# A change to a kernel

A Trainium2 kernel in raw Bass. Each change is traced through the code before it is run; then its result is given, and at the end why.

## The inputs

From the reference program:

~~~python
D_MODEL = 2048
BATCH = 1
SEQ = 512
DEPTH = 1
HEAD_DIM = 128
ATTN_HEADS = 8
ATTN_KV_HEADS = 2
ATTN_WIDTH = ATTN_HEADS * HEAD_DIM
KV_WIDTH = ATTN_KV_HEADS * HEAD_DIM
DN_HEADS = 8
DN_KEY_DIM = 128
DN_VAL_DIM = 128
DN_KEY_WIDTH = DN_HEADS * DN_KEY_DIM
DN_VAL_WIDTH = DN_HEADS * DN_VAL_DIM
MIX_WIDTH = ATTN_WIDTH + DN_VAL_WIDTH
N_DIR = 2
DN_QKV_WIDTH = 2 * DN_KEY_WIDTH + DN_VAL_WIDTH
IN_WIDTH = ATTN_WIDTH + 2 * KV_WIDTH + DN_QKV_WIDTH + DN_VAL_WIDTH + 2 * N_DIR * DN_HEADS
SHORT_CONV = 3
FFN_CONV = 3
D_FF = 5632
GRID_W = 64
ROPE_THETA = 10000.0
Q_BLOCK = 128
DN_CHUNK = 64
NORM_EPS = 1e-6
N_MOD = 6
kernel_name = "hymba_axial_gqa_gated_deltanet_convffn_adaln"
_drawn_inputs = setup_inputs
def setup_inputs(seed: int = 0) -> dict:
    key = jax.random.key(seed)
    ks = jax.random.split(key, 17)
    f32 = jnp.float32
    nrm = lambda k_, shape, s: jax.random.normal(k_, shape, f32) * s
    x = jax.random.normal(ks[0], (BATCH, SEQ, D_MODEL), f32)
    c = jax.random.normal(ks[1], (BATCH, D_MODEL), f32)
    w_ada = nrm(ks[2], (DEPTH, D_MODEL, N_MOD * D_MODEL), D_MODEL ** -0.5)
    b_ada = nrm(ks[3], (DEPTH, N_MOD * D_MODEL), 0.02)
    w_in = nrm(ks[4], (DEPTH, D_MODEL, IN_WIDTH), D_MODEL ** -0.5)
    attn_q_norm = 1.0 + nrm(ks[5], (DEPTH, HEAD_DIM), 0.02)
    attn_k_norm = 1.0 + nrm(ks[6], (DEPTH, HEAD_DIM), 0.02)
    dn_conv_w = nrm(ks[7], (DEPTH, SHORT_CONV, DN_QKV_WIDTH), SHORT_CONV ** -0.5)
    dn_A_log = jnp.log(jax.random.uniform(ks[8], (DEPTH, N_DIR, DN_HEADS), f32, 1.0, 16.0))
    dt = jnp.exp(jax.random.uniform(ks[9], (DEPTH, N_DIR, DN_HEADS), f32,
                                    float(np.log(1e-3)), float(np.log(1e-1))))
    dn_dt_bias = dt + jnp.log(-jnp.expm1(-dt))
    dn_norm_w = 1.0 + nrm(ks[10], (DEPTH, DN_VAL_DIM), 0.02)
    w_out = nrm(ks[11], (DEPTH, MIX_WIDTH, D_MODEL), MIX_WIDTH ** -0.5)
    w_up = nrm(ks[12], (DEPTH, D_MODEL, 2 * D_FF), D_MODEL ** -0.5)
    w_ffn_conv = nrm(ks[13], (DEPTH, FFN_CONV, 2 * D_FF), FFN_CONV ** -0.5)
    b_ffn_conv = nrm(ks[14], (DEPTH, 2 * D_FF), 0.02)
    w_down = nrm(ks[15], (DEPTH, D_FF, D_MODEL), D_FF ** -0.5)
    final_norm = 1.0 + nrm(ks[16], (D_MODEL,), 0.02)
    return {"x": x, "c": c, "w_ada": w_ada, "b_ada": b_ada, "w_in": w_in,
            "attn_q_norm": attn_q_norm, "attn_k_norm": attn_k_norm, "dn_conv_w": dn_conv_w,
            "dn_A_log": dn_A_log, "dn_dt_bias": dn_dt_bias, "dn_norm_w": dn_norm_w,
            "w_out": w_out, "w_up": w_up, "w_ffn_conv": w_ffn_conv, "b_ffn_conv": b_ffn_conv,
            "w_down": w_down, "final_norm": final_norm}
def setup_inputs(seed=0):
    import zlib
    import numpy as np
    out = dict(_drawn_inputs(seed))
    spreads = {}
    factors = {'attn_q_norm': 8.0,
     'attn_k_norm': 8.0,
     'dn_norm_w': 7.012,
     'b_ffn_conv': 4.912,
     'final_norm': 2.906}
    for name, (base, spread) in spreads.items():
        noise = np.random.default_rng([zlib.crc32(name.encode()), seed]).standard_normal(out[name].shape)
        drawn = base * np.exp(spread * noise) if base else spread * noise
        out[name] = __import__('jax').numpy.asarray(drawn.astype(out[name].dtype))
    for name, factor in factors.items():
        out[name] = (out[name] * factor).astype(out[name].dtype)
    return out
~~~

## The kernel

This version passes the check below. Parts that the changes do not touch are left out, as marked.

~~~python
from contextlib import ExitStack
import concourse.bass as bass
from concourse import mybir
ALU = mybir.AluOpType
ACT = mybir.ActivationFunctionType
AX = mybir.AxisListType
F32 = mybir.dt.float32
F32R = mybir.dt.float32r
BF16 = mybir.dt.bfloat16
P = 128
S = 512
DM = 2048
KT = DM // P
NB = S // P
HEADS = 8
KV_HEADS = 2
DFF = 5632
FT = DFF // P
CHUNKS = 4
FC = FT // CHUNKS
EPS = 1e-6
LOG_EXP = "natural_log_exp_and_others"
BIG = 1e30
UK = 8
# ... lines 25 to 29 left out
C_ID, C_ONE, C_EPS, C_ROT = 0, 128, 256, 258
# ... lines 31 to 41 left out
V_CONV = 115
V_FCONV = V_CONV + 72
V_FB = V_FCONV + 264
V_N = V_FB + 88
# ... lines 46 to 55 left out
    for d, (upto, after) in enumerate(((p <= f, p > f), (p >= f, p < f))):
# ... lines 57 to 78 left out
        self.sem, self.per = sem, per
    def after(self, i, k=None):
        return self.sem, i * self.per + (self.per if k is None else k)
def build(nc, A, out):
    ctx = ExitStack()
    with ctx:
        def sb(name, shape, dt=F32, where=ctx):
            return where.enter_context(nc.sbuf_tensor(name, shape, dt))
        def sem(name):
            return ctx.enter_context(nc.semaphore(name))
        def signal(name, per=1):
            return Signal(sem(name), per)
        act_hi = sb("act_hi", [P, KT, S], F32R)
# ... lines 92 to 96 left out
        act_lo = sb("act_lo", [P, KT, S], F32R)
        raw = [sb(f"raw{i}", [P, UK, P]) for i in range(2)]
        w_hi = [sb(f"w_hi{i}", [P, UK, P], F32R) for i in range(2)]
        w_lo = [sb(f"w_lo{i}", [P, UK, P], F32R) for i in range(2)]
        cst = sb("cst_sb", [P, C_N])
        col = sb("col", [P, V_N])
# ... lines 103 to 165 left out
        mh_hi = sb("mh_hi", [P, FC, S], F32R, mlp)
        mh_lo = sb("mh_lo", [P, FC, S], F32R, mlp)
        rstd = sb("rstd", [P, S], F32, mlp)
        gp = sb("gp", [P, 2, S + 2], F32, mlp)
        sb("after_gp", [P, 120], F32, mlp)
        cv = sb("cv", [P, 2, S], F32, mlp)
        prod = sb("prod", [P, S], F32, mlp)
        hn2 = sb("hn2", [P, 2, S], F32, mlp)
        hT = sb("hT", [P, KT, S], F32, mlp)
        sqacc = sb("sqacc", [P, S], F32, mlp)
        sq = sb("sq", [P, S], F32, mlp)
# ... lines 177 to 183 left out
        mhf_hi = mh_hi[:].rearrange("p t n -> p (t n)")
        mhf_lo = mh_lo[:].rearrange("p t n -> p (t n)")
        pw = [ctx.enter_context(nc.psum_tensor(f"pw{i}", [P, S], F32)) for i in range(2)]
        pdt = ctx.enter_context(nc.psum_tensor("pd", [P, 6, S], F32))
        pd = [pdt[:, i, :] for i in range(6)]
# ... lines 189 to 194 left out
        first_bank = [pw[0][:], pw[1][:], pd[0], pd[1], pd[2], pd[3]]
        summed_rows = [k for k in range(KT) if k not in TURNED_ROWS]
        def first_steps(j, k):
            return len(summed_rows) * j + summed_rows.index(k) + 1
        def first_turns(j, k):
            return len(TURNED_ROWS) * j + TURNED_ROWS.index(k) + 1
# ... lines 201 to 211 left out
        ones = cst[:, C_ONE:C_ONE + P]
# ... lines 213 to 215 left out
        w_in, w_out, w_up, w_down = A["w_in"][0], A["w_out"][0], A["w_up"][0], A["w_down"][0]
        HEAD0 = 8
        OUT0 = HEAD0 + 10 * HEADS
        MLP0 = OUT0 + 2 * KT
        MLP_PER = 4 * FC + 2 * KT
        raw_in = [sem(f"raw_in{i}") for i in range(2)]
        hi_made = signal("hi_made")
        lo_made = signal("lo_made")
        unit_used = signal("unit_used")
        tile_taken = signal("tile_taken")
        out_taken = signal("out_taken")
        up_taken = signal("up_taken")
        consts_in, x_loaded, rows_in, c_in = sem("consts_in"), sem("x_loaded"), sem("rows_in"), sem("c_in")
# ... lines 229 to 235 stand in the diff
        first_sum, first_out = signal("first_sum"), signal("first_out")
        ada_step = signal("ada_step", KT)
        ada_sum = signal("ada_sum")
        ada_out = signal("ada_out")
        block = ctx.enter_context(nc.Block())
        conv_step = signal("conv_step", 9)
        gcur_made = signal("gcur_made")
        gu_made = signal("gu_made", 2)
# ... lines 244 to 313 left out
        sq_made, sq_added = signal("sq_made", KT), signal("sq_added", KT)
        ssum, rstd_step, scale2_made = signal("ssum"), signal("rstd_step", 2), signal("scale2_made")
        sqacc_step = signal("sqacc_step")
        h2_step, h2_hi, h2_lo = signal("h2_step", KT), signal("h2_hi", KT), signal("h2_lo", KT)
        sqacc_again = signal("sqacc_again")
        fconv_step = signal("fconv_step", 6)
        fsilu, fprod = signal("fsilu"), signal("fprod")
        mh_hi_made, mh_lo_made = signal("mh_hi_made"), signal("mh_lo_made")
# ... lines 322 to 324 left out
        TAPS = 3
        @block.sync
        def _(sp):
            sp.dma_start(cst[:, 0:C_FIRST], A["shape_constants"][:, 0:C_FIRST]).then_inc(consts_in, 16)
            sp.dma_start(rows[0:16, 5, :], A["c"].rearrange("o (n p) -> (o n) p", p=P)).then_inc(c_in, 16)
            for b in range(NB):
                sp.dma_start(x_in[:, b, :], A["x"][0, b * P:(b + 1) * P, :]).then_inc(x_loaded, 16)
            sp.dma_start(cst[:, C_FIRST:C_N], A["shape_constants"][:, C_FIRST:C_N]).then_inc(more_in, 16)
            sp.dma_start(wba, w_in[:, COL_BA:COL_BA + 32].rearrange("(k p) n -> p k n", p=P)).then_inc(ba_in, 16)
            def load(slot, u, src, n_k, first=False):
                if not first:
                    sp.wait_ge(lo_made.sem, u - 1)
                sp.dma_start(raw[slot][:, 0:n_k, :], src.rearrange("(k p) n -> p k n", p=P)).then_inc(raw_in[slot], 16)
            def tile(u, w, column, first=False):
                for j in range(2):
                    load(j, u + j, w[j * UK * P:(j + 1) * UK * P, bass.ds(column, P)], UK, first)
            def first_unit(u):
                rows_of = lambda k0, k1: w_in[k0 * P:k1 * P, :]
                if u >= 9 and u % 3 != 1:
                    k0 = 12 if u == 9 else 14
                    src, dst = rows_of(k0, k0 + 2)[:, COL_KA:COL_KA + 4 * P], raw[u % 2][:].rearrange("p (k t) n -> p k (t n)", t=4)
                elif u < 9 and u % 3 < 2:
                    c0 = (COL_KA, COL_VA)[u % 3]
                    src, dst = rows_of(4 * (u // 3), 4 * (u // 3) + 4)[:, c0:c0 + 2 * P], \
                        raw[u % 2][:].rearrange("p (k t) n -> p k (t n)", t=2)
                else:
                    src, dst = rows_of(4 * (u // 3), 4 * (u // 3) + 4), None
                if u >= 2:
                    sp.wait_ge(lo_made.sem, u - 1)
                if dst is not None:
                    sp.dma_start(dst, src.rearrange("(k p) n -> p k n", p=P)).then_inc(raw_in[u % 2], 16)
                    return
                by_tile = raw[u % 2][:].rearrange("p (k t) n -> p k t n", t=2)
                for t, (c0, landed) in enumerate(((COL_K, raw_in[u % 2]), (COL_Q, q_in))):
                    sp.dma_start(by_tile[:, :, t, :], src[:, c0:c0 + P].rearrange("(k p) n -> p k n", p=P)).then_inc(landed, 16)
            for u in range(12):
                first_unit(u)
            for t, c0 in ((2, COL_V), (3, COL_QA), (4, COL_Z)):
                tile(HEAD0 + 2 * t, w_in, c0)
            with sp.Fori(2, HEADS + 1) as after:
                for t, c0 in enumerate((COL_K, COL_Q, COL_V, COL_QA, COL_Z)):
                    tile(HEAD0 - 10 + 10 * after + 2 * t, w_in, after * P + (c0 - P))
            out_rows = w_out.rearrange("(k g p) n -> g p k n", g=2, p=P)
            for g in range(2):
                with sp.Fori(0, KT // 2) as i:
# ... lines 370 to 383 stand in the diff
            for b in range(NB):
                for i, scaled in enumerate((scaled_v, scaled_a)):
                    sp.wait_ge(scaled.sem, b + 1)
                    sp.dma_start(out[0, b * P:(b + 1) * P, i * half:(i + 1) * half], otok[:, b, i * half:(i + 1) * half]) \
                        .then_inc(stored, 16)
            sp.wait_ge(stored, 2 * 16 * NB)
        def at(t, i, width=S):
            return t[:, bass.ds(i * width, width)]
        @block.gpsimd
        def _(pool):
            for j, (k0, k1) in enumerate(PIECES):
                for k in range(KT):
                    slot, landed, _ = first_slot(j, k)
# ... lines 397 to 402 left out
                    pool.dma_start(slot.rearrange("p (s n) -> p s n", s=2), rows_k[:, :, k0 * P:k1 * P]).then_inc(landed, 16)
# ... lines 404 to 406 left out
            def ada_load(h, k, first=False):
                if not (first and k < 2):
                    pool.wait_ge(ada_step.sem, h * KT + k - 1)
                pool.dma_start(ada_w[k % 2][:], A["w_ada"][0, k * P:(k + 1) * P, bass.ds((4 + h) * ADA_W, ADA_W)]) \
                    .then_inc(ada_in[k % 2], 16)
            def head(h, first=False):
                loads = {0: (2,), 1: (3,), 2: (4,), 3: (5, 6), 4: (7, 8), 5: (9, 10), 6: (11, 12, 13, 14, 15)}
                ada_load(h, 0, first)
                ada_load(h, 1, first)
                for n in range(LEVELS):
# ... lines 417 to 423 left out
                    nc.gpsimd.tensor_tensor(LTm, CT, mask, ALU.mult).then_inc(lm_made.sem, 1)
# ... lines 425 to 436 left out
        def _(act):
# ... lines 438 to 450 left out
            def split(q, slot, ahead=True):
                act.wait_ge(raw_in[slot], 16 * (q + 1))
                if ahead:
                    act.wait_ge(unit_used.sem, 2 * q + slot - 1)
                nc.scalar.activation(w_hi[slot][:], raw[slot][:], ACT.Copy).then_inc(hi_made.sem, 1)
            def evacuate(h, t, first=False):
                act.wait_ge(unit_used.sem, HEAD0 + 10 * h + 2 * t + 2)
# ... lines 458 to 463 left out
                nc.scalar.activation(dst, pw[t % 2][:], ACT.Copy).then_inc(tile_taken.sem, 1)
            act.wait_ge(*c_sum.after(0))
            nc.scalar.activation(cond[:], pd[3][:, 0:KT], ACT.Silu).then_inc(cond_made.sem, 1)
            nc.scalar.preload_act_table_set(LOG_EXP)
            act.wait_ge(*gate_row_sum.after(0))
            nc.scalar.activation(gates[:, 0, :], pd[2][:, 0:16], ACT.Copy).then_inc(gates_made.sem, 1)
# ... lines 470 to 477 left out
            nc.scalar.activation(nrm[:, 1, :], nrm[:, 0, :], ACT.Ln, scale=1.0 / DM, bias=eps1).then_inc(x_rstd.sem, 1)
# ... lines 479 to 486 left out
            for m in range(KT):
                act.wait_ge(*xt_sum.after(0, m + 1))
                nc.scalar.activation(x_feat[:, m, :], pd[m % 4], ACT.Copy).then_inc(x_turned.sem, 1)
# ... lines 490 to 492 left out
            for j, (k0, k1) in enumerate(PIECES):
                act.wait_ge(*first_out.after(j))
                for m in range(k0, k1):
                    nc.scalar.activation(act_hi[:, m, :], x_feat[:, m, :], ACT.Identity, scale=mod[:, 16 + m:17 + m],
                                         bias=mod[:, m:m + 1]).then_inc(hn_hi.sem, 1)
                    if m >= 2:
                        act.wait_ge(*hn_lo.after(0, m - 1))
                    nc.scalar.activation(hn_tmp[m % 2], x_feat[:, m, :], ACT.Identity, scale=mod[:, 16 + m:17 + m],
                                         bias=mod[:, m:m + 1]).then_inc(hn_full.sem, 1)
# ... lines 502 to 556 left out
            def head(h, first=False, out=False):
# ... lines 558 to 573 left out
                nc.scalar.activation(sqa, at(mixedf, h), ACT.Square).then_inc(sq_done.sem, 1)
                nc.scalar.activation(at(mixedf, HEADS + h), at(mixedf, HEADS + h), ACT.Silu).then_inc(silu_done.sem, 1)
                for part in (0, 1, 2):
                    act.wait_ge(*conv_step.after(h, 3 * (part + 1)))
                    nc.scalar.activation(act3[:, part, :], act3[:, part, :], ACT.Silu).then_inc(silu_done.sem, 1)
                    if part < 2:
                        act.wait_ge(*silu_done.after(h, part + 2))
                        nc.scalar.activation(tmp[:, part, :], act3[:, part, :], ACT.Square).then_inc(sq_done.sem, 1)
# ... lines 582 to 587 left out
                for i, (bank, scale, eps) in enumerate(((3, 1.0, eps1), (5, float(P), eps128), (2, 1.0 / P, eps1))):
                    act.wait_ge(*ss_sum.after(h, i + 1))
                    nc.scalar.activation(rstds[i], pd[bank], ACT.Ln, scale=scale, bias=eps).then_inc(ln_done.sem, 1)
# ... lines 591 to 600 left out
                for i, (to, bank) in enumerate(((ktf, pd[2]), (vtf, pd[0]))):
                    act.wait_ge(*tr_sum.after(h, i + 1))
                    nc.scalar.activation(to, bank, ACT.Copy).then_inc(tok_done.sem, 1)
# ... lines 604 to 607 left out
                def turned(b):
                    act.wait_ge(*pt_sum.after(h, b + 1))
                    nc.scalar.activation(PT[:, :, b * P:(b + 1) * P], blocks(pd[0]), ACT.Copy).then_inc(pt_taken.sem, 1)
                def level(n):
# ... lines 612 to 617 left out
                    nc.scalar.activation(Zf, zb, ACT.Copy).then_inc(z_taken.sem, 1)
# ... lines 619 to 642 left out
                nc.scalar.activation(two(TT), pd23, ACT.Copy).then_inc(tt_taken.sem, 1)
                def new_value(c):
                    nc.scalar.activation(vh[:, 0, :], pd[0][:, c * P:(c + 1) * P], ACT.Copy).then_inc(vf_made.sem, 1)
# ... lines 646 to 648 left out
                nc.scalar.activation(two(WT[:]), pd23, ACT.Copy).then_inc(wt_taken.sem, 1)
# ... lines 650 to 660 left out
                nc.scalar.activation(tmp[:, 1, :], pd[2], ACT.Ln, scale=1.0 / P, bias=eps1).then_inc(onorm.sem, 1)
                act.wait_ge(*onorm.after(h, 2))
                nc.scalar.activation(tmp[:, 1, :], tmp[:, 1, :], ACT.Exp, scale=-0.5).then_inc(onorm.sem, 1)
            head(0, first=True)
            with act.Fori(1, HEADS - 1) as h:
# ... lines 666 to 671 left out
            for m in range(10, KT):
                split((OUT0 + m + 1) // 2, (m + 1) % 2)
                for t in range(3 * (m - 10), min(3 * (m - 9), KT)):
                    act.wait_ge(*x2_sum.after(0, t + 1))
                    nc.scalar.activation(hT[:, t, :], pd[t % 6], ACT.Copy).then_inc(x2_taken.sem, 1)
                take_sum(m)
            def square(m):
                act.wait_ge(out_taken.sem, m + 1)
# ... lines 680 to 689 stand in the diff
                act.wait_ge(*rstd_step.after(i, 1))
                nc.scalar.activation(rstd[:], rstd[:], ACT.Exp, scale=-0.5).then_inc(rstd_step.sem, 1)
            inverse_rms(0)
            act.wait_ge(out_taken.sem, KT)
            nc.scalar.activation(gp[:, :, 0:1], cst[:, C_ZERO:C_ZERO + 2].unsqueeze(2), ACT.Copy).then_inc(up_taken.sem, 1)
            nc.scalar.activation(gp[:, :, S + 1:S + 2], cst[:, C_ZERO:C_ZERO + 2].unsqueeze(2), ACT.Copy).then_inc(up_taken.sem, 1)
            for m in range(KT):
# ... lines 697 to 705 stand in the diff
                        act.wait_ge(unit_used.sem, 2 * pair + 2 * part + 2)
                        act.wait_ge(fconv_step.sem, 6 * n + 3 * part + 3)
                        nc.scalar.activation(gp[:, part, 1:S + 1], pw[part][:], ACT.Copy).then_inc(up_taken.sem, 1)
                    split(pair + 1, 0)
                    up(0)
                    split(pair + 1, 1)
                    act.wait_ge(fconv_step.sem, 6 * n + 9)
                    nc.scalar.activation(cv[:, 0, :], cv[:, 0, :], ACT.Silu).then_inc(fsilu.sem, 1)
                    split(pair + 2, 0)
                    up(1)
                    split(pair + 2, 1)
                    act.wait_ge(*fprod.after(n))
                    act.wait_ge(unit_used.sem, 2 * base)
                    nc.scalar.activation(at(mhf_hi, f), prod[:], ACT.Copy).then_inc(mh_hi_made.sem, 1)
                def down(m, j=None):
                    split(base + 2 * FC + m + 1, 0)
# ... lines 722 to 732 stand in the diff
                        for j in range(2):
                            down(2 * i + j, j)
                else:
                    with act.Fori(0, KT) as m:
                        down(m)
            def turned(m, j):
# ... lines 739 to 745 stand in the diff
                turned(KT - 2 + j, j)
            act.wait_ge(*ssum.after(1))
            nc.scalar.activation(nrm[:, 1, :], pd[0][:, 0:NB], ACT.Ln, scale=1.0 / DM, bias=eps1).then_inc(rstd_step.sem, 1)
            act.wait_ge(*rstd_step.after(1, 1))
            nc.scalar.activation(nrm[:, 2, :], nrm[:, 1, :], ACT.Exp, scale=-0.5).then_inc(rstd_step.sem, 1)
            act.wait_ge(*rstd_step.after(1))
            act.wait_ge(fin_taken.sem, KT)
            for b in range(NB):
# ... lines 754 to 756 left out
        def _(dve):
            V = nc.vector
            def low(q, slot):
                dve.wait_ge(hi_made.sem, 2 * q + slot + 1)
                V.tensor_tensor(w_lo[slot][:], raw[slot][:], w_hi[slot][:].bitcast(F32), ALU.subtract).then_inc(lo_made.sem, 1)
            def first_add(j, k):
                acc = first_accumulator(j)
                n = first_steps(j, k)
                w, landed, value = first_slot(j, k)
                dve.wait_ge(landed, value)
                if k == 0:
# ... lines 768 to 771 left out
                    V.tensor_scalar(acc, w, cond[:, k:k + 1], None, ALU.mult).then_inc(first_step.sem, 1)
                else:
                    dve.wait_ge(first_step.sem, n - 1)
                    V.scalar_tensor_tensor(acc, w, cond[:, k:k + 1], acc, ALU.mult, ALU.add).then_inc(first_step.sem, 1)
            def first_columns(j):
# ... lines 777 to 779 left out
                V.tensor_tensor(mod[:, k0:k1], pd[5][:, 0:n], col[:, V_BADA + k0:V_BADA + k1], ALU.add)
                V.scalar_tensor_tensor(mod[:, 16 + k0:16 + k1], pd[5][:, n:2 * n], 1.0, col[:, V_BADA + 16 + k0:V_BADA + 16 + k1],
                                       ALU.add, ALU.add).then_inc(first_out.sem, 1)
            def ada_one(h, k):
                w = ada_w[k % 2][:]
                dve.wait_ge(ada_in[k % 2], 16 * (8 * h + k // 2 + 1))
                if k == 0:
                    V.tensor_scalar(ada_acc[:], w, cond[:, k:k + 1], None, ALU.mult).then_inc(ada_step.sem, 1)
                else:
                    dve.wait_ge(ada_step.sem, KT * h + k)
                    V.scalar_tensor_tensor(ada_acc[:], w, cond[:, k:k + 1], ada_acc[:], ALU.mult, ALU.add).then_inc(ada_step.sem, 1)
            def ada_columns(h):
                dve.wait_ge(*ada_sum.after(h))
                V.tensor_tensor(at(mod, h + 4, 8), pd[5][:, 0:8], at(col, h + 4, 8), ALU.add).then_inc(ada_out.sem, 1)
            def normed(m):
                dve.wait_ge(*hn_hi.after(0, m + 1))
                dve.wait_ge(*hn_full.after(0, m + 1))
                V.tensor_tensor(act_lo[:, m, :], hn_tmp[m % 2], act_hi[:, m, :].bitcast(F32), ALU.subtract).then_inc(hn_lo.sem, 1)
            dve.wait_ge(*cond_made.after(0))
            lows = ({12: 0, 14: 1}, {6: 2, 10: 3, 14: 4}, {6: 5, 10: 6, 14: 7}, {8: 8, 12: 9, 14: 10}, {12: 11})
            for j, (k0, k1) in enumerate(PIECES):
                for k in summed_rows:
                    first_add(j, k)
                    if j == 0 and k == 6:
                        dve.wait_ge(*cols_sum.after(0))
                        V.tensor_copy(col[:, 0:443], pd[0][:, 0:443]).then_inc(cols_made.sem, 1)
                        V.tensor_copy(col[:, 443:V_N], pd[1][:, 0:V_N - 443]).then_inc(cols_made.sem, 1)
                    if k in lows[j]:
                        low(lows[j][k] // 2, lows[j][k] % 2)
                    if j == 1 and k == 13:
                        dve.wait_ge(*ba_split.after(0, 1))
                        V.tensor_tensor(wba_lo[:], wba, wba_hi[:].bitcast(F32), ALU.subtract).then_inc(ba_split.sem, 1)
# ... lines 812 to 830 left out
            V.scalar_tensor_tensor(flat(1), t_x, 0.0, log_x, ALU.max, ALU.add).then_inc(gate_v.sem, 1)
            dve.wait_ge(*gate_v.after(0, 3))
            V.scalar_tensor_tensor(four(flat(1)), four(flat(1)), -1.0, gates[:, 1, :].unsqueeze(1).broadcast_to([P, NB, 16]),
                                   ALU.mult, ALU.mult).then_inc(gate_v.sem, 1)
            V.scalar_tensor_tensor(t_b, t_b, 0.0, log_b, ALU.min, ALU.subtract).then_inc(gate_v.sem, 1)
# ... lines 836 to 839 left out
            def kv_rotated(g):
                dve.wait_ge(*kv_rot.after(g))
                V.tensor_tensor(rotsin, pd[1], sinT, ALU.mult).then_inc(kv_step.sem, 1)
                V.tensor_tensor(ka[:, g, :], ka[:, g, :], cosT, ALU.mult).then_inc(kv_step.sem, 1)
                dve.wait_ge(*kv_step.after(g, 3))
                V.tensor_tensor(ka[:, g, :], ka[:, g, :], rotsin, ALU.add).then_inc(kv_step.sem, 1)
# ... lines 846 to 869 left out
            def head(h, first=False, out=False):
# ... lines 871 to 941 left out
                def level(n):
                    dve.wait_ge(*a_sum.after(h, n))
                    for d in range(2):
                        part = alternate(Tf[d], 1 << n)[:, :, d]
# ... lines 946 to 983 left out
                V.tensor_tensor(EG[:], EG[:], both(act3[:, 1, :]), ALU.mult).then_inc(qd_made.sem, 1)
# ... lines 985 to 987 left out
                V.tensor_scalar(at(mixedf, h), pd[1], 1.0, None, ALU.mult).then_inc(av_taken.sem, 1)
                spread = ktok[:].unsqueeze(1).broadcast_to([P, 2, NB, P])
                dve.wait_ge(*tok_done.after(h, 1))
                V.tensor_tensor(kg, spread, factor(3), ALU.mult).then_inc(kg_made.sem, 1)
                V.tensor_tensor(kd, spread, factor(2), ALU.mult).then_inc(kd_made.sem, 1)
                s(7)
                ada_next(11)
                for c in range(NB):
# ... lines 996 to 1002 left out
                    for d in range(2):
                        if c < NB - 1:
# ... lines 1005 to 1008 left out
                            else:
                                dve.wait_ge(*state_made.after(h, 2 * (c - 1) + d + 1))
                                V.scalar_tensor_tensor(st[:, d, :], st[:, d, :], glast[:, d, cc:cc + 1], pd[2 + d][:, 0:P],
                                                       ALU.mult, ALU.add).then_inc(state_made.sem, 1)
# ... lines 1013 to 1016 left out
                V.scalar_tensor_tensor(act3[:, 1, :], pd[4], col[:, V_DNW:V_DNW + 1], tmp[:, 1, :],
                                       ALU.mult, ALU.mult).then_inc(mix_step.sem, 1)
                dve.wait_ge(*mix_step.after(h, 1))
                V.tensor_tensor(at(mixedf, HEADS + h), act3[:, 1, :], at(mixedf, HEADS + h), ALU.mult).then_inc(mix_step.sem, 1)
            head(0, first=True)
            with dve.Fori(1, HEADS - 1) as h:
# ... lines 1023 to 1027 left out
            V.tensor_scalar(mod[:, 64:80], mod[:, 64:80], 1.0, None, ALU.add).then_inc(scale2_made.sem, 1)
            dve.wait_ge(*mx_lo.after(0))
            V.memset(sqacc[:], 0.0).then_inc(sqacc_step.sem, 1)
            def residual(unit_end, m, bank, gate):
                dve.wait_ge(unit_used.sem, unit_end)
                V.scalar_tensor_tensor(at(hTf, m), bank, mod[:, bass.ds(gate + m, 1)], at(hTf, m), ALU.mult, ALU.add) \
                    .then_inc(out_taken.sem, 1)
            def add_square(m):
                dve.wait_ge(sq_made.sem, m + 1)
                dve.wait_ge(sqacc_step.sem, 1 + m)
                V.tensor_tensor(sqacc[:], sqacc[:], sq[:], ALU.add).then_inc(sqacc_step.sem, 1)
            def add_sum(t):
                dve.wait_ge(*x2_taken.after(0, t + 1))
                dve.wait_ge(sums_taken.sem, t + 1)
                V.scalar_tensor_tensor(hT[:, t, :], sums[t], mod[:, 32 + t:33 + t], hT[:, t, :], ALU.mult, ALU.add) \
                    .then_inc(sums_added.sem, 1)
            for m in range(10, KT):
                low((OUT0 + m + 1) // 2, (m + 1) % 2)
                for t in range(max(0, 3 * (m - 11)), 3 * (m - 10)):
                    if t < 12:
                        add_sum(t)
            low((OUT0 + KT) // 2, 1)
# ... lines 1050 to 1061 stand in the diff
                dve.wait_ge(*h2_hi.after(0, m + 1))
                V.scalar_tensor_tensor(act_lo[:, m, :], hn2[:, m % 2, :], mod[:, 48 + m:49 + m], act_hi[:, m, :].bitcast(F32),
                                       ALU.add, ALU.subtract).then_inc(h2_lo.sem, 1)
            for m in range(KT):
                if m >= 2:
                    dve.wait_ge(*h2_lo.after(0, m - 1))
                V.scalar_tensor_tensor(hn2[:, m % 2, :], hT[:, m, :], mod[:, 64 + m:65 + m], rstd[:], ALU.mult, ALU.mult) \
# ... lines 1069 to 1124 stand in the diff
            chunk(CHUNKS - 1, last=True)
            dve.wait_ge(*rstd_step.after(1))
            dve.wait_ge(fin_taken.sem, KT)
            for b in range(NB):
                left = otok[:, b, 0:DM // 2]
                V.tensor_scalar(left, left, nrm[:, 2, b:b + 1], None, ALU.mult).then_inc(scaled_v.sem, 1)
        @block.tensor
        def _(pe):
            M, TR = pe.matmul, pe.transpose
            def out_part(g, q, slot, ks):
                if ks[0] == 0:
                    pe.wait_ge(lo_made.sem, 2 * q + slot + 1)
                for k in ks:
                    t = OUT_TILES[g][k]
                    M(pw[slot][:], w_hi[slot][:, k, :], act_hi[:, t, :], start=k == 0, stop=False)
                    M(pw[slot][:], w_hi[slot][:, k, :], act_lo[:, t, :], start=False, stop=False)
                    ins = M(pw[slot][:], w_lo[slot][:, k, :], act_hi[:, t, :], start=False, stop=k == UK - 1)
                if ks[-1] == UK - 1:
                    ins.then_inc(unit_used.sem, 1)
            def part(q, slot, ks, bank, n_k=UK, k0=None, hi=act_hi, lo=act_lo, ready=None):
                k0 = slot * UK if k0 is None else k0
                ks = range(n_k) if ks is None else ks
                if ks[0] == 0:
                    pe.wait_ge(lo_made.sem, 2 * q + slot + 1)
                for k in ks:
                    if ready:
                        pe.wait_ge(*ready(k0 + k))
                    first, last = slot == 0 and k == 0, slot == 1 and k == n_k - 1
                    M(bank, w_hi[slot][:, k, :], hi[:, k0 + k, :], start=first, stop=False)
                    M(bank, w_hi[slot][:, k, :], lo[:, k0 + k, :], start=False, stop=False)
                    ins = M(bank, w_lo[slot][:, k, :], hi[:, k0 + k, :], start=False, stop=last)
                if ks[-1] == n_k - 1:
                    ins.then_inc(unit_used.sem, 1)
# ... lines 1158 to 1170 left out
            def whole(q, bank, n_k=(UK, UK), hi=act_hi, lo=act_lo, ready=None):
                part(q, 0, None, bank, n_k=n_k[0], k0=0, hi=hi, lo=lo, ready=ready)
                part(q, 1, None, bank, n_k=n_k[1], k0=n_k[0], hi=hi, lo=lo, ready=ready)
# ... lines 1174 to 1184 left out
            M(pd[2][:, 0:32], ones[0:1, :], arow, start=True, stop=True).then_inc(gate_row_sum.sem, 1)
# ... lines 1186 to 1196 left out
            def first_turned(j, k):
                w, landed, value = first_slot(j, k)
                pe.wait_ge(landed, value)
# ... lines 1200 to 1219 left out
            def first_unit(u, k0, k1, end=True):
                if k0 % 4 == 0 or u % 3 != 1:
                    pe.wait_ge(lo_made.sem, u + 1)
                s = u % 2
                tiles = (0, 1, 2, 3) if u in (9, 11) else ((0, 1), (2, 3), (4, 5))[u % 3 if u < 9 else 2]
                base = 4 * (u // 3) if u not in (9, 11) else k0
# ... lines 1226 to 1305 left out
            def head(h, g, first=False, out=False):
# ... lines 1307 to 1445 left out
                for c in range(NB):
                    at_block = (c, NB - 1 - c)
                    if c:
# ... lines 1449 to 1452 left out
                        for d, cc in enumerate(at_block):
                            M(blk(pd[4], cc), st[:, d, :], blk(EG[:, d, :], cc), start=False, stop=True, skip_group_check=True)
                    for d, cc in enumerate(at_block):
                        pe.wait_ge(*new_made[d].after(h, c + 1))
                        if c < NB - 1:
                            M(pd[2 + d][:, 0:P], kd[:, d, cc, :], vh[:, d, :], start=True, stop=True).then_inc(s_sum.sem, 1)
                    for d, cc in enumerate(at_block):
                        ins = M(blk(pd[4], cc), vh[:, d, :], DD[:, d, cc, :], start=c == 0 and d == 0, stop=True,
# ... lines 1461 to 1465 left out
                M(pd[2], ones, tmp[:, 0, :], start=True, stop=True).then_inc(sso_sum.sem, 1)
            head(0, 0, first=True)
            with pe.Fori(1, HEADS // 2) as h:
                head(h, 0)
            with pe.Fori(HEADS // 2, HEADS - 1) as h:
# ... lines 1471 to 1473 left out
            for m in range(10, KT):
                pe.wait_ge(sums_taken.sem, m - 1)
                out_part(0, (OUT0 + m) // 2, m % 2, range(UK))
# ... lines 1477 to 1482 left out
                    for b in range(NB):
                        ins = TR(pd[t % 6][:, b * P:(b + 1) * P], xs[:, t % X_SLOTS, b, :], ident)
                    ins.then_inc(x2_sum.sem, 1)
            pe.wait_ge(*mx_lo.after(0))
            for m in range(2):
                pe.wait_ge(sums_taken.sem, KT - 1 + m)
                out_part(1, (OUT0 + KT) // 2, m, range(UK))
            with pe.Fori(1, KT // 2) as i:
# ... lines 1491 to 1506 stand in the diff
                    pe.wait_ge(out_taken.sem, KT * (c + 1) + m - 1)
                    pe.wait_ge(mh_lo_made.sem, FC * c + 6)
# ... lines 1509 to 1515 stand in the diff
                    down(0, 0)
                    down(1, 1)
                with pe.Fori(1 if last else 0, KT // 2) as i:
                    for j in range(2):
                        down(2 * i + j, j)
                        if last:
                            turn_back(2 * i + j - 2, j)
            chunk(0, first=True)
            with pe.Fori(1, CHUNKS - 1) as c:
                chunk(c)
            chunk(CHUNKS - 1, last=True)
# ... lines 1527 to 1533 stand in the diff
_INS = ["x", "c", "w_ada", "b_ada", "w_in", "attn_q_norm", "attn_k_norm", "dn_conv_w", "dn_A_log", "dn_dt_bias",
        "dn_norm_w", "w_out", "w_up", "w_ffn_conv", "b_ffn_conv", "w_down", "final_norm"]
def kernel(**inputs):
    import numpy as np
    import concourse.bacc as bacc
    from concourse.bass_utils import run_bass_kernel_spmd
    nc = bacc.Bacc("TRN2", target_bir_lowering=False, num_devices=1)
# ... lines 1541 to 1551 left out
~~~

## The check

Each version is built for the chip and then run in the instruction-level simulator with its race detector on. The run must end, and the outputs must be finite and agree with the reference within bounds. A version can fail by a data race, a semaphore race, a deadlock, NaN or inf, wrong values, a read of memory that it has not written, or a refusal by the build. The simulator fills memory that was never written with NaN and refuses most reads of bytes that still belong to an earlier tile.

## Change 1, to the kernel above

~~~diff
--- before.py
+++ after.py
@@ -229,7 +229,7 @@
         x2_in, stored, ba_in, small_in = [sem(f"x2_in{i}") for i in range(X_SLOTS)], sem("stored"), sem("ba_in"), sem("small_in")
         lvl_in = [sem(f"lvl_in{i}") for i in range(2)]
         ada_in = [sem(f"ada_in{i}") for i in range(2)]
-        q_in = sem("q_in")
+        q_in, up_in = sem("q_in"), [sem(f"up_in{i}") for i in range(2)]
         summed_in = [sem(f"summed_in{i}") for i in range(len(summed_slots))]
         turned_in = [sem(f"turned_in{i}") for i in range(2)]
         first_step, first_gemv = signal("first_step"), signal("first_gemv")
@@ -370,14 +370,23 @@
                     for j in range(2):
                         sp.wait_ge(lo_made.sem, OUT0 + KT * g - 1 + 2 * i + j)
                         sp.dma_start(raw[j][:], out_rows[g][:, :, bass.ds((2 * i + j) * P, P)]).then_inc(raw_in[j], 16)
-            with sp.Fori(0, CHUNKS) as c:
-                with sp.Fori(0, FC) as f:
+            def chunk(c, first=0):
+                with sp.Fori(first, FC) as f:
                     for part in range(2):
                         tile(MLP0 + MLP_PER * c + 4 * f + 2 * part, w_up, part * DFF + (c * FC + f) * P)
                 with sp.Fori(0, KT) as m:
                     u = MLP0 + MLP_PER * c + 4 * FC + 2 * m
                     for j, (k0, n_k) in enumerate(((0, 6), (6, FC - 6))):
                         load(j, u + j, w_down[bass.ds((c * FC + k0) * P, n_k * P), bass.ds(m * P, P)], n_k)
+            for i in range(4):
+                sp.wait_ge(lo_made.sem, MLP0 + i - 1)
+                by_tile = raw[i % 2][:].rearrange("p (k t) n -> p k t n", t=2)
+                for t, landed in enumerate((raw_in[i % 2], up_in[i % 2])):
+                    rows_i = w_up[4 * i * P:4 * (i + 1) * P, t * DFF:t * DFF + P]
+                    sp.dma_start(by_tile[:, :, t, :], rows_i.rearrange("(k p) n -> p k n", p=P)).then_inc(landed, 16)
+            chunk(0, first=1)
+            with sp.Fori(1, CHUNKS) as c:
+                chunk(c)
             for j in range(2):
                 load(j, MLP0 + CHUNKS * MLP_PER + j, w_down[0:UK * P, 0:P], UK)
             half = DM // 2
@@ -680,10 +689,14 @@
                 act.wait_ge(sqacc_step.sem, 1 + m)
                 nc.scalar.activation(sq[:], at(hTf, m), ACT.Square).then_inc(sq_made.sem, 1)
             split((OUT0 + KT) // 2, 1)
-            with act.Fori(0, KT // 2) as i:
+            with act.Fori(0, KT // 2 - 1) as i:
                 for j in range(2):
                     split((OUT0 + KT) // 2 + i + 1, j)
                     square(2 * i + j)
+            for j in range(2):
+                act.wait_ge(up_in[j], 16)
+                split(MLP0 // 2, j)
+                square(KT - 2 + j)
             def inverse_rms(i):
                 act.wait_ge(*ssum.after(i))
                 nc.scalar.activation(rstd[:], pd[0], ACT.Ln, scale=1.0 / DM, bias=eps1).then_inc(rstd_step.sem, 1)
@@ -697,9 +710,24 @@
                 act.wait_ge(*h2_step.after(0, m + 1))
                 nc.scalar.activation(act_hi[:, m, :], hn2[:, m % 2, :], ACT.Identity, bias=mod[:, 48 + m:49 + m]) \
                     .then_inc(h2_hi.sem, 1)
-            def chunk(c, last=False):
+                if m in (6, 10):
+                    act.wait_ge(up_in[(6, 10).index(m)], 32)
+                    split(MLP0 // 2 + 1, (6, 10).index(m))
+            def first_up(part):
+                act.wait_ge(unit_used.sem, MLP0 + 4)
+                act.wait_ge(fconv_step.sem, 3 * part + 3)
+                nc.scalar.activation(gp[:, part, 1:S + 1], pw[part][:], ACT.Copy).then_inc(up_taken.sem, 1)
+            split(MLP0 // 2 + 2, 0)
+            first_up(0)
+            first_up(1)
+            split(MLP0 // 2 + 2, 1)
+            act.wait_ge(fconv_step.sem, 9)
+            nc.scalar.activation(cv[:, 0, :], cv[:, 0, :], ACT.Silu).then_inc(fsilu.sem, 1)
+            act.wait_ge(*fprod.after(0))
+            nc.scalar.activation(mh_hi[:, 0, :], prod[:], ACT.Copy).then_inc(mh_hi_made.sem, 1)
+            def chunk(c, first=0, last=False):
                 base = MLP0 // 2 + MLP_PER // 2 * c
-                with act.Fori(0, FC) as f:
+                with act.Fori(first, FC) as f:
                     n = FC * c + f
                     pair = base + 2 * f
                     def up(part):
@@ -722,11 +750,12 @@
                     split(base + 2 * FC + m + 1, 1)
                     if last:
                         act.wait_ge(out_taken.sem, KT * CHUNKS + m + 1)
-                        act.wait_ge(sqacc_step.sem, KT + 1 + m)
+                        act.wait_ge(sqacc_step.sem, KT + m)
                         nc.scalar.activation(sq[:], at(hTf, m), ACT.Square).then_inc(sq_made.sem, 1)
                         if j is not None:
                             turned(m - 2, j)
                 if last:
+                    nc.scalar.preload_act_table_set(LOG_EXP)
                     down(0)
                     down(1)
                     with act.Fori(1, KT // 2) as i:
@@ -739,7 +768,8 @@
                 act.wait_ge(fin_sum.sem, m + 1)
                 nc.scalar.activation(otok[:, :, bass.ds(m * P, P)], pd[1 + j].rearrange("p (b n) -> p b n", n=P), ACT.Copy) \
                     .then_inc(fin_taken.sem, 1)
-            with act.Fori(0, CHUNKS - 1) as c:
+            chunk(0, first=1)
+            with act.Fori(1, CHUNKS - 1) as c:
                 chunk(c)
             chunk(CHUNKS - 1, last=True)
             for j in range(2):
@@ -1050,12 +1080,17 @@
             for t in range(12, KT):
                 add_sum(t)
             dve.wait_ge(*sums_added.after(0))
-            with dve.Fori(0, KT // 2) as i:
+            def out_tile(i, j, last=False):
+                m = 2 * i + j
+                low((OUT0 + KT) // 2 + i + 1, j)
+                residual(OUT0 + KT + m + 1, m, pw[j][:], 32)
+                if not last:
+                    add_square(m)
+            with dve.Fori(0, KT // 2 - 1) as i:
                 for j in range(2):
-                    m = 2 * i + j
-                    low((OUT0 + KT) // 2 + i + 1, j)
-                    residual(OUT0 + KT + m + 1, m, pw[j][:], 32)
-                    add_square(m)
+                    out_tile(i, j)
+            out_tile(KT // 2 - 1, 0)
+            out_tile(KT // 2 - 1, 1, last=True)
             dve.wait_ge(*rstd_step.after(0))
             dve.wait_ge(*scale2_made.after(0))
             def h2_low(m):
@@ -1069,56 +1104,66 @@
                     .then_inc(h2_step.sem, 1)
                 if m:
                     h2_low(m - 1)
+                if m in (8, 12):
+                    low(MLP0 // 2 + 1, (8, 12).index(m))
             h2_low(KT - 1)
             V.memset(cv[:, 0, 0:1], 0.0).then_inc(fconv_step.sem, 3)
             V.memset(cv[:, 1, 0:1], 0.0).then_inc(fconv_step.sem, 3)
-            def chunk(c, last=False):
+            def convolve(n, part):
+                w = [col[:, bass.ds(V_FCONV + 2 * FT * j + part * FT + n, 1)] for j in range(TAPS)]
+                bias = col[:, bass.ds(V_FB + part * FT + n, 1)]
+                dve.wait_ge(up_taken.sem, 2 * n + part + 3)
+                V.tensor_scalar(cv[:, part, :], gp[:, part, 0:S], w[0], bias, ALU.mult, ALU.add) \
+                    .then_inc(fconv_step.sem, 1)
+                for j in (1, 2):
+                    dve.wait_ge(fconv_step.sem, 6 * n + 6 + 3 * part + j)
+                    V.scalar_tensor_tensor(cv[:, part, :], gp[:, part, j:j + S], w[j], cv[:, part, :], ALU.mult, ALU.add) \
+                        .then_inc(fconv_step.sem, 1)
+            def gated(n, f):
+                dve.wait_ge(*fsilu.after(n))
+                dve.wait_ge(*fconv_step.after(n + 1))
+                V.tensor_tensor(prod[:], cv[:, 0, :], cv[:, 1, :], ALU.mult).then_inc(fprod.sem, 1)
+                dve.wait_ge(*mh_hi_made.after(n))
+                V.tensor_tensor(at(mhf_lo, f), prod[:], at(mhf_hi, f).bitcast(F32), ALU.subtract) \
+                    .then_inc(mh_lo_made.sem, 1)
+            low(MLP0 // 2 + 2, 0)
+            convolve(0, 0)
+            low(MLP0 // 2 + 2, 1)
+            convolve(0, 1)
+            gated(0, 0)
+            def chunk(c, first=0, last=False):
                 base = MLP0 // 2 + MLP_PER // 2 * c
-                with dve.Fori(0, FC) as f:
+                with dve.Fori(first, FC) as f:
                     n = FC * c + f
                     pair = base + 2 * f
-                    def convolve(part):
-                        w = [col[:, bass.ds(V_FCONV + 2 * FT * j + part * FT + n, 1)] for j in range(TAPS)]
-                        bias = col[:, bass.ds(V_FB + part * FT + n, 1)]
-                        dve.wait_ge(up_taken.sem, 2 * n + part + 3)
-                        V.tensor_scalar(cv[:, part, :], gp[:, part, 0:S], w[0], bias, ALU.mult, ALU.add) \
-                            .then_inc(fconv_step.sem, 1)
-                        for j in (1, 2):
-                            dve.wait_ge(fconv_step.sem, 6 * n + 6 + 3 * part + j)
-                            V.scalar_tensor_tensor(cv[:, part, :], gp[:, part, j:j + S], w[j], cv[:, part, :], ALU.mult, ALU.add) \
-                                .then_inc(fconv_step.sem, 1)
                     low(pair + 1, 0)
-                    convolve(0)
+                    convolve(n, 0)
                     low(pair + 1, 1)
                     low(pair + 2, 0)
-                    convolve(1)
+                    convolve(n, 1)
                     low(pair + 2, 1)
-                    dve.wait_ge(*fsilu.after(n))
-                    dve.wait_ge(*fconv_step.after(n + 1))
-                    V.tensor_tensor(prod[:], cv[:, 0, :], cv[:, 1, :], ALU.mult).then_inc(fprod.sem, 1)
-                    dve.wait_ge(*mh_hi_made.after(n))
-                    V.tensor_tensor(at(mhf_lo, f), prod[:], at(mhf_hi, f).bitcast(F32), ALU.subtract) \
-                        .then_inc(mh_lo_made.sem, 1)
+                    gated(n, f)
                 def down(m, j, reused=True):
                     low(base + 2 * FC + m + 1, 0)
                     low(base + 2 * FC + m + 1, 1)
                     residual(2 * base + 4 * FC + 2 * m + 2, m, pw[j][:], 80)
                     if last:
-                        dve.wait_ge(sq_made.sem, KT + m + 1)
-                        dve.wait_ge(sqacc_step.sem, KT + 1 + m)
-                        V.tensor_tensor(sqacc[:], sqacc[:], sq[:], ALU.add).then_inc(sqacc_step.sem, 1)
                         if reused:
                             dve.wait_ge(fin_sum.sem, m - 1)
                         dve.wait_ge(out_taken.sem, KT * CHUNKS + m + 1)
                         V.tensor_scalar(hn2[:, j, :], at(hTf, m), col[:, bass.ds(V_FN + m, 1)], None, ALU.mult) \
                             .then_inc(fin_made.sem, 1)
+                        dve.wait_ge(sq_made.sem, KT + m + 1)
+                        dve.wait_ge(sqacc_step.sem, KT + m)
+                        V.tensor_tensor(sqacc[:], sqacc[:], sq[:], ALU.add).then_inc(sqacc_step.sem, 1)
                 if last:
                     down(0, 0, reused=False)
                     down(1, 1, reused=False)
                 with dve.Fori(1 if last else 0, KT // 2) as i:
                     for j in range(2):
                         down(2 * i + j, j)
-            with dve.Fori(0, CHUNKS - 1) as c:
+            chunk(0, first=1)
+            with dve.Fori(1, CHUNKS - 1) as c:
                 chunk(c)
             V.memset(sqacc[:], 0.0).then_inc(sqacc_again.sem, 1)
             dve.wait_ge(*sqacc_again.after(0))
@@ -1491,16 +1536,32 @@
                 for j in range(2):
                     pe.wait_ge(out_taken.sem, 2 * i + j - 1)
                     out_part(1, (OUT0 + KT) // 2 + i, j, range(UK))
-            pe.wait_ge(sqacc_step.sem, KT + 1)
+            pe.wait_ge(sqacc_step.sem, KT)
             pe.wait_ge(*x2_taken.after(0))
-            M(pd[0], ones, sqacc[:], start=True, stop=True).then_inc(ssum.sem, 1)
+            M(pd[0], ones, sqacc[:], start=True, stop=False)
+            pe.wait_ge(sq_made.sem, KT)
+            M(pd[0], ones, sq[:], start=False, stop=True).then_inc(ssum.sem, 1)
+            def first_up():
+                pe.wait_ge(out_taken.sem, KT)
+                pe.wait_ge(up_taken.sem, 2)
+                for i in range(4):
+                    pe.wait_ge(lo_made.sem, MLP0 + i + 1)
+                    for k in range(4):
+                        m = 4 * i + k
+                        pe.wait_ge(*h2_lo.after(0, m + 1))
+                        for t in range(2):
+                            w = 2 * k + t
+                            M(pw[t][:], w_hi[i % 2][:, w, :], act_hi[:, m, :], start=m == 0, stop=False)
+                            M(pw[t][:], w_hi[i % 2][:, w, :], act_lo[:, m, :], start=False, stop=False)
+                            ins = M(pw[t][:], w_lo[i % 2][:, w, :], act_hi[:, m, :], start=False, stop=m == KT - 1)
+                    ins.then_inc(unit_used.sem, 1)
             def chunk(c, first=False, last=False):
                 base = MLP0 // 2 + MLP_PER // 2 * c
-                def up(f, ready=None):
+                def up(f):
                     for j in range(2):
                         pe.wait_ge(out_taken.sem, KT * (c + 1) - 1 + j)
                         pe.wait_ge(up_taken.sem, 2 * (FC * c + f) + j + 1)
-                        whole(base + 2 * f + j, pw[j][:], ready=ready if j == 0 else None)
+                        whole(base + 2 * f + j, pw[j][:])
                 def down(m, j):
                     q, bank = base + 2 * FC + m, pw[j][:]
                     pe.wait_ge(up_taken.sem, 2 * FC * (c + 1) + 1 + j)
@@ -1509,7 +1570,7 @@
                     part(q, 0, None, bank, n_k=6, k0=0, hi=mh_hi, lo=mh_lo)
                     part(q, 1, None, bank, n_k=FC - 6, k0=6, hi=mh_hi, lo=mh_lo, ready=lambda k: (mh_lo_made.sem, FC * c + k + 1))
                 if first:
-                    up(0, ready=lambda k: h2_lo.after(0, k + 1))
+                    first_up()
                 with pe.Fori(1 if first else 0, FC) as f:
                     up(f)
                 if last:
@@ -1527,7 +1588,7 @@
             for j in range(2):
                 pe.wait_ge(fin_taken.sem, KT - 3 + j)
                 turn_back(KT - 2 + j, j)
-            pe.wait_ge(sqacc_step.sem, 2 * KT + 1)
+            pe.wait_ge(sqacc_step.sem, 2 * KT)
             for b in range(NB):
                 ins = M(pd[0][:, b:b + 1], sqacc[:, b * P:(b + 1) * P], ones[:, 0:1], start=True, stop=True)
             ins.then_inc(ssum.sem, 1)
~~~

### Trace

1. Hunks in order.
 - Semaphores: adds `up_in[0..1]`.
 - sync: the first up pair (4 units) becomes row-blocked, two DMAs per unit (value half on `raw_in`, gate half on `up_in`); `chunk(0, first=1)`, then Fori 1..3.
 - act: the last out_w pair peels; splits of units MLP0+2 and MLP0+3 sit in the h2 loop at m=6, 10; `first_up`; the table preload moves; the `sqacc_step` wait drops by one.
 - vector: the last `add_square(15)` goes; lows at m=8, 12; `convolve` and `gated` are hoisted; in the last chunk the square add moves after `hn2`.
 - tensor: ssum becomes two matmuls (sqacc, sq); `first_up` interleaves `pw[0]` and `pw[1]`; the final wait becomes 2*KT.

2. Numbers. HEAD0=8, OUT0=88, MLP0=120, MLP_PER=4*11+32=76, so MLP0//2=60 and (OUT0+KT)//2=52. Out units g=1 are 104..119, pairs 52..59. Unit u needs `raw_in[u%2]` at 16*(u//2+1). Each of the four new units adds 16 to `raw_in[i%2]`, so later counts hold. `up_in[j]` gets 16 from unit 120+j and 32 from 122+j.

3. Is `raw` overwritten early? For i=0 the wait is lo_made >= 119, meaning the lows of units 0..118 are done, unit 118 being slot 0's previous user. For i=2 the wait is 121, so low(120) is done. `lo_made` is incremented in unit order by one engine. `load` waits u-1 likewise: u=124 needs 123. Two DMAs share unit i's slot with disjoint destinations. Two `up_in[0]` increments cannot overlap: unit 122 issues after low(120), which follows split(120), which waited `up_in[0]` 16. The same holds for `raw_in`.

4. Is the source layout right? Rows 4i*128 to 4(i+1)*128, columns 0..127 and DFF..DFF+127. `by_tile` index is k*2+t, and PE uses w=2*k+t, m=4*i+k, with `pw[t]`. Sixteen rows times two tiles: the mapping agrees.

5. act order. Old loop: `split(52,0)` left out, `split(52,1)`, then i=0..7 does split(53+i, j), square(2i+j). New: i=0..6 splits 53..59, then split(60,j), square(14+j). The same order plus the up_in wait. Split(q,slot) waits unit_used >= 2q+slot-1: for 120, 119 units used, slot 0's last user 118 is used. Fine.

6. vector order for out: `low(52+i+1, j)`, residual 104+m+1 units, add_square. Last pair: i=7 gives low(60,j). residual(15) waits unit_used 120. The dropped add_square leaves sqacc_step at 1 (memset)+15=16=KT. PE waits sqacc_step>=16 then sq_made>=16. square(15) on act waits out_taken 16 and sqacc_step 16, which is add_square(14) done, so `sq` is free; sq then holds square 15. Sum equals squares 0..15. Yes.

7. Are these fp32 operands legal, `ones` and `sq` both F32? The old matmul used F32 `ones` and `sqacc`; `sq` is F32 too. `pd[0]`, start then stop, is the same full bank, so the accumulation is well formed. The first matmul has no increment; ssum on the second fires on completion, and matmuls complete in program order per the Trainium skill's TensorE page.

8. Is `sq` overwritten while PE reads it? The next write to `sq` is in the last chunk, down(0) on act. Act waits ssum in `inverse_rms(0)` first. The wait sqacc_step >= KT+m at m=0 is 16, already met; sq's reader then was PE, finished before ssum. At m=1: 17, the add of m=0 done. Is `sqacc` memset counted? It increments `sqacc_again`, and the vector waits it. The memset overwrites sqacc after PE read it, ordered since vector waited rstd_step(0), which follows ssum. Vector add m waits sqacc_step KT+m: 16 at m=0, met; add 0 makes 17. m=15 makes 32 = 2*KT, which PE waits. Counts agree.

9. h2 loop on act: at m=6, after h2_hi(6), wait up_in[0]>=32 and split(61,0), unit 122: raw_in 16*62, and unit_used >= 121, so unit 120 used by PE. PE `first_up` uses unit 120 after h2_lo 1..4 and lo_made 121. h2_lo(3) comes from the vector at iteration 4, needing h2_hi(3) from act. Act has issued hi through 6 before the split. Could hi(5), hi(6) depend on the split? No. Vector iteration m: waits h2_lo count m-1, writes hn2, then h2_low(m-1). hi(6) needs h2_step(6). Vector at iteration 7 does h2_low(6), at 8 h2_low(7), which needs hi(7). Act's hi(7) comes after split(61,0), which needs unit 120 used, needing h2_lo 4, already made. DMA of unit 122 needs lo_made 121, given by low(60,0) earlier. No cycle. Vector at m=8 then does low(61,0): hi_made 123, split(61,0) precedes hi(7). Fine.

10. m=10: split(61,1), unit 123: unit_used >= 122, unit 121 used needs h2_lo 8. h2_lo(7) is made at vector m=8 before low(61,0); it needs hi(7), issued. hi(8..10) need h2_step(8..10): vector m=9 needs h2_low(8), hi(8), after split(61,0). Fine. low(61,1) at m=12 follows h2_low(11), which needs hi(11), after split(61,1). Fine. Is w_lo slot reuse safe? low waits only hi_made, but split waited for unit_used of the slot's previous user, which covers w_lo.

11. `first_up` on PE waits out_taken 16, so pw banks have been read, and up_taken 2, the gp zero columns. Act issues these after `inverse_rms(0)` and before the h2 loop, so they precede. PE banks: pw[0], pw[1] are separate banks with interleaved groups; start per bank at m==0 and stop at m==15. Unit_used increments 4, total 124.

12. After the loop, act: split(62,0), unit 124: unit_used >= 123, raw_in 16*63. Load of 124 waits lo_made 123, low(61,0): met. Unit 122 used needs h2_lo 12; vector reaches that. first_up(0): unit_used>=124, fconv_step>=3. The vector increments 3 twice by memsets: 6 in all. Old condition for n=0: 3*part+3, same. For unit_used 124, PE needs h2_lo 16 and lo_made 124: h2_low(15) and low(61,1) come before the vector's low(62,0). Good. first_up(1): fconv>=6. Then split(62,1): unit_used >= 124, raw_in 63; load 125 waits lo_made 124, met. Vector: low(62,0), convolve(0,0) waits up_taken 3; low(62,1), convolve(0,1) waits 4. Silu waits fconv 9, cv[0] taps done: 6+3. Good. gated: fsilu 1, fconv_step after(1)=12, prod, mh_hi waited, mh_lo.

13. Does act write `cv[:,0]` by Silu before vector memset columns? Vector memsets precede in order; convolve(0,0) overwrites cv after the memset on the same engine, overlapping column 0 only with an earlier vector write. No wait separates memset from tensor_scalar itself except up_taken 3, which needs fconv>=3 on act. For part 1, first_up(1) needs 6. Ordered.

14. chunk(0, first=1): f=1, pair=62; old loop at f=0 split pair+1, pair+2 = 61, 62. New covers 61 and 62, so f=1 begins at 63, matching. Does the old f=0 wait `unit_used >= 2*base` guard mh_hi in the removed path? For c=0 it is 120, implied. At f=1, `up(0)` waits unit_used 2*62+2=126: PE up(1) whole(62) makes 125, 126. PE up(1) waits up_taken 3 and 4, out_taken 15/16: met by first_up(0), first_up(1). Gp reuse: fconv 6*1+3+3=... for part 0, 9: convolve(0,0) finished. Good.

15. Sync chunk(0, first=1): f=1 units 124..127; down u = 120+44+2m=164. c=3 ends 120+304; final dummy 424. Down waits in PE: mh_lo FC*c+k+1, unchanged.

16. Last chunk, vector: `hn2[:, j]` needs out_taken 64+m+1; reused waits fin_sum m-1. The square add now follows. Act down(m): sq waits sqacc KT+m, add of m-1. `turned(m-2)` waits fin_sum m-1; PE turn_back(m-2) waits fin_made presumably, already made at m-2. Vector's down(m) needs fin_sum m-1 before add m; act's turned follows sq(m). No cycle: fin_sum m-1 depends on turn_back(m-2), issued after PE down(m), which depends on low of m and out_taken of m-2. PE down(m)'s split on act precedes turned. turn_back(m-2) may wait fin_taken of m-4, done by act at down(m-2). Fine.

17. The preload of LOG_EXP sits before down(0) of the last chunk. Subsequent act functions are Copy and Square, then Ln, Exp and Identity. The Trainium skill's ScalarE page says cheap functions appear in every set as filler and that a load precedes any activation needing one. No prior Silu follows it: the last Silu is in the f loop. `preload` is already used in the kernel.

18. Forecast: every moved count closes. The riskiest new access is the PE read of `sq` as the last square, closed by `pe.wait_ge(sq_made.sem, KT)` before it and by act's wait on ssum before the next write. The `up_in` count at 32 closes by the lo_made chain of step 3. The version is expected to pass.

Verdict before the run: it passes the check (chance of passing: 84 in 100).

### Result

The version passed the check. It also gave the right result on a Trainium2 chip.

## Why change 1 passed

A near version failed with a data race:

~~~text
RaceCondition: Single-core race (core 0)
WRITE(cv) without proper synchronization with prior op WRITE(cv) which is DVE instruction #1073, but this WRITE is only synchronized with DVE instructions through #1072.
Prior Instruction I-3856 : DVE Memset out=[dt.float32@cv_set:[[1024, 128], [1, 1]]] mode=Const constant=0  update:S[fconv_step]+=3
[cut]
~~~

From that version to this one:

~~~diff
--- before.py
+++ after.py
@@ -716,4 +716,5 @@
             def first_up(part):
                 act.wait_ge(unit_used.sem, MLP0 + 4)
+                act.wait_ge(fconv_step.sem, 3 * part + 3)
                 nc.scalar.activation(gp[:, part, 1:S + 1], pw[part][:], ACT.Copy).then_inc(up_taken.sem, 1)
             split(MLP0 // 2 + 2, 0)
~~~

The change hoists the first convolution out of the loop, so the ordering that `up` had inside `chunk` must be supplied again, here in `first_up`. The easiest place to break is column 0 of `cv`. The vector engine writes `V.memset(cv[:, 0, 0:1], 0.0)` and later `convolve(0, 0)` writes all of `cv[:, 0, :]`. The only wait of `convolve` before that write is `up_taken.sem` at 3, so the order has to travel through the scalar engine. There `act.wait_ge(fconv_step.sem, 3 * part + 3)` asks for 3 for part 0, the increment of the first memset, and 6 for part 1, both memsets.

The near version lacked exactly that line. `first_up(0)` then waited only for `unit_used` at 124, which covers the vector work PE had waited for, up to `h2_lo` 16, made just before the memsets. The message fits: the `cv` write is synchronized through #1072, while the memset is #1073. The memset is likely the part 0 one, and the second write likely the `tensor_scalar` in `convolve(0, 0)`.

The deciding rule comes from the message: program order on the vector engine does not order two writes to the same bytes. In the earlier kernel, `act.wait_ge(fconv_step.sem, 6 * n + 3 * part + 3)` in `up` did this. The near version on a chip: not run.

The trace in hindsight. Step 13 decided it: it found that nothing separates memset from `tensor_scalar` "except up_taken 3, which needs fconv>=3 on act", which is the line the near version lacked. Step 18 named the `sq` read as the riskiest instead.

One false label, in step 1: "value half on `raw_in`, gate half on `up_in`". Part 0, whose columns signal `raw_in`, goes through Silu, so it is the gate. Step 1 also says that "the table preload moves": the diff only adds `nc.scalar.preload_act_table_set(LOG_EXP)` in the last chunk and removes no preload.

Step 16 rests on a guess about a left-out line ("presumably" `fin_made`). The pass shows no deadlock or race there in the simulator, and the chip run gave the right result.

To carry over. When the first trip of a loop is hoisted into its own helper, check that every wait of the loop body is carried over or already implied, including one on another engine that indirectly orders two writes of the same vector-engine buffer.
